# Start-up rework: tensor engine warm-up operands, first weight chunk split into quarters, first activation table, and the conditioning SiLU moved into the first feed-forward

A Trainium2 kernel in raw Bass, reviewed for correctness before it was run.

## The reference

~~~python
import math
import jax, jax.numpy as jnp
from jax import lax
import numpy as np
D_MODEL = 1024
BATCH = 1
SEQ = 256
DEPTH = 2
MIX_WIDTH = D_MODEL
ATT_WIDTH = MIX_WIDTH // 2
FOURIER_WIDTH = MIX_WIDTH - ATT_WIDTH
N_HEADS = 8
HEAD_DIM = ATT_WIDTH // (2 * N_HEADS)
V_HEAD_DIM = 2 * HEAD_DIM
N_FGROUPS = 4
FGROUP_DIM = FOURIER_WIDTH // N_FGROUPS
IN_COLS = 3 * ATT_WIDTH + FOURIER_WIDTH
D_FF = ((8 * D_MODEL + 3 * 256 - 1) // (3 * 256)) * 256
Q_BLOCK = 128
LN_EPS = 1e-5
SUBLN_EPS = 1e-5
ALPHA = (2.0 * DEPTH) ** 0.25
BETA = (8.0 * DEPTH) ** -0.25
LAMBDA_STD = 0.1
def layer_norm(x, g, b):
    x32 = x.astype(jnp.float32)
    mu = jnp.mean(x32, axis=-1, keepdims=True)
    var = jnp.mean(jnp.square(x32 - mu), axis=-1, keepdims=True)
    return ((x32 - mu) * lax.rsqrt(var + LN_EPS) * g + b).astype(x.dtype)
def lambda_init_fn(layer_idx):
    return 0.8 - 0.6 * math.exp(-0.3 * layer_idx)
def diff_attention(q, k, v, lam, lam_init, subln_g):
    B, S = q.shape[0], q.shape[1]
    nb = S // Q_BLOCK
    slopes = jnp.exp2(-8.0 * jnp.arange(1, N_HEADS + 1, dtype=jnp.float32) / N_HEADS)
    kpos = jnp.arange(S, dtype=jnp.float32)
    scale = HEAD_DIM ** -0.5
    qb = q.reshape(B, nb, Q_BLOCK, N_HEADS, 2, HEAD_DIM).transpose(1, 0, 2, 3, 4, 5)
    starts = jnp.arange(nb, dtype=jnp.float32) * Q_BLOCK
    def block(args):
        qi, start = args
        s = jnp.einsum('bqhcd,bkhcd->bhcqk', qi, k).astype(jnp.float32) * scale
        qpos = start + jnp.arange(Q_BLOCK, dtype=jnp.float32)
        dist = jnp.abs(qpos[:, None] - kpos[None, :])
        s = s - slopes[:, None, None, None] * dist[None, None]
        p = jax.nn.softmax(s, axis=-1)
        a = p[:, :, 0] - lam * p[:, :, 1]
        o = jnp.einsum('bhqk,bkhd->bqhd', a.astype(v.dtype), v).astype(jnp.float32)
        o = o * lax.rsqrt(jnp.mean(jnp.square(o), axis=-1, keepdims=True) + SUBLN_EPS)
        o = o * subln_g * (1.0 - lam_init)
        return o.astype(v.dtype)
    out = lax.map(block, (qb, starts))
    return out.transpose(1, 0, 2, 3, 4).reshape(B, S, N_HEADS * V_HEAD_DIM)
def fourier_mix(u, w_f, b_f):
    B, S = u.shape[0], u.shape[1]
    ug = u.reshape(B, S, N_FGROUPS, FGROUP_DIM).astype(jnp.float32)
    f = jnp.fft.fft(ug, axis=3, norm='ortho')
    f = jnp.fft.fft(f, axis=1, norm='ortho').real.astype(u.dtype)
    y = jnp.einsum('bsgc,gcd->bsgd', f, w_f)
    return y.reshape(B, S, FOURIER_WIDTH) + b_f
def swiglu(h, w_gu, w_down):
    gu = jnp.einsum('bsd,df->bsf', h, w_gu)
    g, up = gu[..., :D_FF], gu[..., D_FF:]
    return jnp.einsum('bsf,fd->bsd', jax.nn.silu(g) * up, w_down)
def first_inputs(seed: int = 0) -> dict:
    key = jax.random.key(seed)
    ks = jax.random.split(key, 16)
    f32 = jnp.float32
    nrm = lambda k, shape: jax.random.normal(k, shape, f32)
    return {
        'x': nrm(ks[0], (BATCH, SEQ, D_MODEL)),
        'ln_in_g': 1.0 + 0.01 * nrm(ks[1], (D_MODEL,)),
        'ln_in_b': 0.01 * nrm(ks[2], (D_MODEL,)),
        'w_in': nrm(ks[3], (DEPTH, D_MODEL, IN_COLS)) * D_MODEL ** -0.5,
        'lam_params': LAMBDA_STD * nrm(ks[4], (DEPTH, 4, HEAD_DIM)),
        'subln_g': 1.0 + 0.01 * nrm(ks[5], (DEPTH, V_HEAD_DIM)),
        'w_f': nrm(ks[6], (DEPTH, N_FGROUPS, FGROUP_DIM, FGROUP_DIM)) * FGROUP_DIM ** -0.5,
        'b_f': 0.01 * nrm(ks[7], (DEPTH, FOURIER_WIDTH)),
        'w_o': nrm(ks[8], (DEPTH, MIX_WIDTH, D_MODEL)) * (MIX_WIDTH ** -0.5 * BETA),
        'ln1_g': 1.0 + 0.01 * nrm(ks[9], (DEPTH, D_MODEL)),
        'ln1_b': 0.01 * nrm(ks[10], (DEPTH, D_MODEL)),
        'w_gu': nrm(ks[11], (DEPTH, D_MODEL, 2 * D_FF)) * D_MODEL ** -0.5,
        'w_down': nrm(ks[12], (DEPTH, D_FF, D_MODEL)) * (D_FF ** -0.5 * BETA),
        'ln2_g': 1.0 + 0.01 * nrm(ks[13], (DEPTH, D_MODEL)),
        'ln2_b': 0.01 * nrm(ks[14], (DEPTH, D_MODEL)),
    }
def first_block(x, ln_in_g, ln_in_b, w_in, lam_params, subln_g, w_f, b_f, w_o,
              ln1_g, ln1_b, w_gu, w_down, ln2_g, ln2_b):
    B, S = x.shape[0], x.shape[1]
    h = layer_norm(x, ln_in_g, ln_in_b)
    for l in range(DEPTH):
        lam_init = lambda_init_fn(l)
        proj = jnp.einsum('bsd,de->bse', h, w_in[l])
        q = proj[..., :ATT_WIDTH].reshape(B, S, N_HEADS, 2, HEAD_DIM)
        k = proj[..., ATT_WIDTH:2 * ATT_WIDTH].reshape(B, S, N_HEADS, 2, HEAD_DIM)
        v = proj[..., 2 * ATT_WIDTH:3 * ATT_WIDTH].reshape(B, S, N_HEADS, V_HEAD_DIM)
        u = proj[..., 3 * ATT_WIDTH:]
        lp = lam_params[l].astype(jnp.float32)
        lam = jnp.exp(jnp.sum(lp[0] * lp[1])) - jnp.exp(jnp.sum(lp[2] * lp[3])) + lam_init
        a = diff_attention(q, k, v, lam, lam_init, subln_g[l])
        f = fourier_mix(u, w_f[l], b_f[l])
        mix = jnp.einsum('bse,ed->bsd', jnp.concatenate([a, f], axis=-1), w_o[l])
        h = layer_norm(ALPHA * h + mix, ln1_g[l], ln1_b[l])
        h = layer_norm(ALPHA * h + swiglu(h, w_gu[l], w_down[l]), ln2_g[l], ln2_b[l])
    return h
DEPTH_2 = 1
N_ATTN_HEADS = 8
HEAD_DIM_2 = 64
ATTN_WIDTH = N_ATTN_HEADS * HEAD_DIM_2
N_CONV_GROUPS = 8
CONV_GROUP_DIM = 64
CONV_WIDTH = N_CONV_GROUPS * CONV_GROUP_DIM
CONV_KSIZE = 3
D_FF_2 = 2816
N_SUBLAYERS = 3
N_MOD = 3
EPS = 1e-6
FFN_RES_WEIGHT = 0.5
MIX_IN_WIDTH = 3 * CONV_WIDTH + 3 * ATTN_WIDTH + 2 * D_MODEL
def rmsnorm(x, g):
    xf = x.astype(jnp.float32)
    inv = lax.rsqrt(jnp.mean(xf * xf, axis=-1, keepdims=True) + EPS)
    return (xf * inv).astype(x.dtype) * g
def modulate(x, shift, scale):
    return x * (1 + scale[:, None, :]) + shift[:, None, :]
def swiglu_2(x, w_gu, w_down):
    g, u = jnp.split(x @ w_gu, 2, axis=-1)
    return (jax.nn.silu(g) * u) @ w_down
def short_conv(b_gate, c_gate, xin, conv_w):
    v = c_gate * xin
    S = v.shape[1]
    vp = jnp.pad(v, ((0, 0), (CONV_KSIZE - 1, 0), (0, 0)))
    y = conv_w[0] * vp[:, 0:S, :]
    for k in range(1, CONV_KSIZE):
        y = y + conv_w[k] * vp[:, k:k + S, :]
    return b_gate * y
def stick_breaking_attention(q, k, v):
    S = q.shape[2]
    scale = HEAD_DIM_2 ** -0.5
    qf = q.astype(jnp.float32)
    kf = k.astype(jnp.float32)
    vf = v.astype(jnp.float32)
    outs = []
    for i in range(S // Q_BLOCK):
        start = i * Q_BLOCK
        end = start + Q_BLOCK
        q_blk = qf[:, :, start:end, :]
        k_c = kf[:, :, :end, :]
        v_c = vf[:, :, :end, :]
        z = jnp.einsum('bhqd,bhkd->bhqk', q_blk, k_c) * scale
        t_pos = start + jnp.arange(Q_BLOCK)
        s_pos = jnp.arange(end)
        valid = s_pos[None, :] < t_pos[:, None]
        sp = jnp.where(valid, jax.nn.softplus(z), 0.0)
        rem = lax.cumsum(sp, axis=3, reverse=True) - sp
        log_a = jax.nn.log_sigmoid(z) - rem
        a = jnp.where(valid, jnp.exp(log_a), 0.0)
        outs.append(jnp.einsum('bhqk,bhkd->bhqd', a, v_c))
    return jnp.concatenate(outs, axis=2).astype(q.dtype)
def mixer(u, w_mix_in, b_merge, conv_w, w_conv_out, w_attn_out, w_out):
    B, S, _ = u.shape
    proj = u @ w_mix_in
    idx = [CONV_WIDTH, 2 * CONV_WIDTH, 3 * CONV_WIDTH,
           3 * CONV_WIDTH + ATTN_WIDTH, 3 * CONV_WIDTH + 2 * ATTN_WIDTH,
           3 * CONV_WIDTH + 3 * ATTN_WIDTH, 3 * CONV_WIDTH + 3 * ATTN_WIDTH + D_MODEL]
    cb, cc, cx, q, k, v, ga, gb = jnp.split(proj, idx, axis=-1)
    ya = short_conv(cb, cc, cx, conv_w) @ w_conv_out
    def heads(t):
        return t.reshape(B, S, N_ATTN_HEADS, HEAD_DIM_2).transpose(0, 2, 1, 3)
    o = stick_breaking_attention(heads(q), heads(k), heads(v))
    o = o.transpose(0, 2, 1, 3).reshape(B, S, ATTN_WIDTH)
    yb = o @ w_attn_out
    merged = jax.nn.sigmoid(ga + b_merge[0]) * ya + jax.nn.sigmoid(gb + b_merge[1]) * yb
    return merged @ w_out
def second_inputs(seed: int = 0) -> dict:
    key = jax.random.key(seed)
    ks = jax.random.split(key, 24)
    f32 = jnp.float32
    L, D = DEPTH_2, D_MODEL
    def nrm(k, shape, s):
        return jax.random.normal(k, shape, f32) * s
    return {
        "x": nrm(ks[0], (BATCH, SEQ, D), 1.0),
        "c": nrm(ks[1], (BATCH, D), 1.0),
        "w_ada": nrm(ks[2], (L, D, N_SUBLAYERS * N_MOD * D), 0.5 * D ** -0.5),
        "b_ada": nrm(ks[3], (L, N_SUBLAYERS * N_MOD * D), 0.02),
        "norm1_g": 1.0 + nrm(ks[4], (L, D), 0.02),
        "ffn1_w_gu": nrm(ks[5], (L, D, 2 * D_FF_2), D ** -0.5),
        "ffn1_w_down": nrm(ks[6], (L, D_FF_2, D), D_FF_2 ** -0.5),
        "norm2_g": 1.0 + nrm(ks[7], (L, D), 0.02),
        "w_mix_in": nrm(ks[8], (L, D, MIX_IN_WIDTH), D ** -0.5),
        "b_merge": nrm(ks[9], (L, 2, D), 0.02),
        "conv_w": nrm(ks[10], (L, CONV_KSIZE, CONV_WIDTH), CONV_KSIZE ** -0.5),
        "w_conv_out": nrm(ks[11], (L, CONV_WIDTH, D), CONV_WIDTH ** -0.5),
        "w_attn_out": nrm(ks[12], (L, ATTN_WIDTH, D), ATTN_WIDTH ** -0.5),
        "w_out": nrm(ks[13], (L, D, D), D ** -0.5),
        "norm3_g": 1.0 + nrm(ks[14], (L, D), 0.02),
        "ffn2_w_gu": nrm(ks[15], (L, D, 2 * D_FF_2), D ** -0.5),
        "ffn2_w_down": nrm(ks[16], (L, D_FF_2, D), D_FF_2 ** -0.5),
        "final_g": 1.0 + nrm(ks[17], (D,), 0.02),
    }
def second_block(x, c, w_ada, b_ada, norm1_g, ffn1_w_gu, ffn1_w_down, norm2_g,
              w_mix_in, b_merge, conv_w, w_conv_out, w_attn_out, w_out,
              norm3_g, ffn2_w_gu, ffn2_w_down, final_g):
    B = x.shape[0]
    c_act = jax.nn.silu(c)
    h = x
    for l in range(DEPTH_2):
        mod = (c_act @ w_ada[l] + b_ada[l]).reshape(B, N_SUBLAYERS, N_MOD, D_MODEL)
        u = modulate(rmsnorm(h, norm1_g[l]), mod[:, 0, 0], mod[:, 0, 1])
        h = h + FFN_RES_WEIGHT * mod[:, 0, 2][:, None, :] * swiglu_2(u, ffn1_w_gu[l], ffn1_w_down[l])
        u = modulate(rmsnorm(h, norm2_g[l]), mod[:, 1, 0], mod[:, 1, 1])
        y = mixer(u, w_mix_in[l], b_merge[l], conv_w[l], w_conv_out[l], w_attn_out[l], w_out[l])
        h = h + mod[:, 1, 2][:, None, :] * y
        u = modulate(rmsnorm(h, norm3_g[l]), mod[:, 2, 0], mod[:, 2, 1])
        h = h + FFN_RES_WEIGHT * mod[:, 2, 2][:, None, :] * swiglu_2(u, ffn2_w_gu[l], ffn2_w_down[l])
    return rmsnorm(h, final_g)
def setup_inputs(seed=0):
    out = dict(first_inputs(seed))
    for name, value in second_inputs(seed + 1).items():
        if name != "x":
            out[name + "_2"] = value
    return out
def reference(
    x, ln_in_g, ln_in_b, w_in, lam_params, subln_g, w_f, b_f, w_o, ln1_g, ln1_b, w_gu, w_down,
    ln2_g, ln2_b, c_2, w_ada_2, b_ada_2, norm1_g_2, ffn1_w_gu_2, ffn1_w_down_2, norm2_g_2,
    w_mix_in_2, b_merge_2, conv_w_2, w_conv_out_2, w_attn_out_2, w_out_2, norm3_g_2,
    ffn2_w_gu_2, ffn2_w_down_2, final_g_2,
):
    x = first_block(
        x, ln_in_g, ln_in_b, w_in, lam_params, subln_g, w_f, b_f, w_o, ln1_g, ln1_b, w_gu,
        w_down, ln2_g, ln2_b,
    )
    return second_block(
        x, c_2, w_ada_2, b_ada_2, norm1_g_2, ffn1_w_gu_2, ffn1_w_down_2, norm2_g_2, w_mix_in_2,
        b_merge_2, conv_w_2, w_conv_out_2, w_attn_out_2, w_out_2, norm3_g_2, ffn2_w_gu_2,
        ffn2_w_down_2, final_g_2,
    )
_drawn_inputs = setup_inputs
def setup_inputs(seed=0):
    import zlib
    import numpy as np
    out = dict(_drawn_inputs(seed))
    spreads = {}
    factors = {'ln_in_g': 4.515,
     'ln_in_b': 3.253,
     'lam_params': 4.548,
     'subln_g': 8.0,
     'b_f': 8.0,
     'ln1_g': 3.511,
     'ln1_b': 3.409,
     'ln2_g': 3.604,
     'ln2_b': 3.498,
     'norm1_g_2': 8.0,
     'norm2_g_2': 7.262,
     'b_merge_2': 8.0,
     'norm3_g_2': 64.0,
     'final_g_2': 7.961,
     'w_attn_out_2': 3.144}
    for name, (base, spread) in spreads.items():
        noise = np.random.default_rng([zlib.crc32(name.encode()), seed]).standard_normal(out[name].shape)
        drawn = base * np.exp(spread * noise) if base else spread * noise
        out[name] = __import__('jax').numpy.asarray(drawn.astype(out[name].dtype))
    for name, factor in factors.items():
        out[name] = (out[name] * factor).astype(out[name].dtype)
    return out
~~~

## The kernel before

This version passed the check below.

Parts that the change does not touch are left out, as marked.

~~~python
import math
from contextlib import ExitStack
import numpy as np
import concourse.bass as bass
from concourse import mybir
F32 = mybir.dt.float32
F32R = mybir.dt.float32r
ALU = mybir.AluOpType
ACT = mybir.ActivationFunctionType
AX_X = mybir.AxisListType.X
P = 128
S = 256
D = 1024
KT = D // P
DEPTH = 2
HEADS = 8
ATT = 512
HD = 32
VD = 64
GROUPS = 4
FF = 2816
FT = FF // (2 * P)
SLOTS = 3
CH = 2048
LAYER_CHUNKS = 8 + 4 + 3 * FT
MIX_CHUNKS = 20 + 2 + 2 + 4
N_CHUNKS = DEPTH * LAYER_CHUNKS + 2 * 3 * FT + MIX_CHUNKS
ADA_COLS = 384
ADA_TILES = 9 * D // ADA_COLS
ADA_STEPS = FT - 3
MODS = 3 * KT
SHIFT_SCALE = 2 * KT
HALF = 512
ALPHA = (2.0 * DEPTH) ** 0.25
LN_EPS = 1e-5
SUBLN_EPS = 1e-5
RMS_EPS = 1e-6
LN1_G, LN1_B, LN2_G, LN2_B, B_F, SUBLN, ONE_MINUS_LI, LAM_INIT, LAM_ROWS = 0, 8, 16, 24, 32, 36, 37, 38, 39
LAYER_COLS = LAM_ROWS + 4 * HD
LNI_G, LNI_B, C_COL, B_ADA, NORM_G, B_MERGE, CONV_W = 0, 8, 16, 24, 96, 120, 136
COMMON_COLS = CONV_W + 12
IDENT, TRI, ONES, MASK, DFT_S, DFT_C, DIST, Q_SCALE = 0, 128, 256, 384, 768, 1024, 1280, 1792
CONST_COLS = Q_SCALE + 4
LN_ROWS, GATE_ROWS, FINAL_ROW = 0, 10, 13
WORK = 10888
COS = S // 2 + 1
HUGE = 3.0e38
V0, V1, Q0, K0, Q1, K1, U0, U1, O0, G0 = 0, 1, 2, 3, 4, 5, 6, 7, 8, 12
def fused_blocks(nc, x, stream, ada, w_f, layer_params, common_params, rows, consts32, out):
    with ExitStack() as ctx:
        def sb(name, shape, dt=F32):
            return ctx.enter_context(nc.sbuf_tensor(name, shape, dt))
        def sem(name):
            return ctx.enter_context(nc.semaphore(name))
# ... lines 55 to 155 left out
        banks = ctx.enter_context(nc.psum_tensor("bank", [P, 8, 512], F32))
        B = [banks[:, i, :] for i in range(8)]
        GATE, UP = banks[:, 0:2, :], banks[:, 2:4, :]
        RES = B[4:8]
        SCORES = B[4:8]
        XT = B[2:6]
        def copy_bank(n):
            return B[0] if n == 5 else B[6]
        raw_landed = [sem(f"raw_landed{i}") for i in range(SLOTS)]
        hi_ready = sem("hi_ready")
        lo_ready = sem("lo_ready")
        chunk_done = sem("chunk_done")
        consts_landed = sem("consts_landed")
        ident_landed = sem("ident_landed")
        common_landed = sem("common_landed")
        first_half_landed = sem("first_half_landed")
        first_half_hi = sem("first_half_hi")
        first_half_lo = sem("first_half_lo")
        x_landed = [sem(f"x_landed{b}") for b in range(4)]
        params_landed = sem("params_landed")
        wf_landed = sem("wf_landed")
        gain_rows_landed = sem("gain_rows_landed")
        gate_rows_landed = sem("gate_rows_landed")
        final_row_landed = sem("final_row_landed")
        ada_landed = sem("ada_landed")
        ada_step = sem("ada_step")
        shifts_reduced = sem("shifts_reduced")
        gates_reduced = sem("gates_reduced")
        ones_ready = sem("ones_ready")
        ada_kept = sem("ada_kept")
        gates_kept = sem("gates_kept")
        gate_sums_kept = sem("gate_sums_kept")
        c_act_ready = sem("c_act_ready")
        mods_step = sem("mods_step")
        proj_evac = sem("proj_evac")
        res_bank = sem("res_bank")
        gated = sem("gated")
        summed = sem("summed")
        bn_done = sem("bn_done")
        moments_ready = sem("moments_ready")
        squares_done = sem("squares_done")
        spread_ready = sem("spread_ready")
        left_done = sem("left_done")
        left_gated = sem("left_gated")
        left_added = sem("left_added")
# ... lines 201 to 291 left out
        FIRST_Z = {0: 0, 1: 1, 2: 2, 3: 3, 5: 4}
        Z_MADE = {0: 0, 1: 3, 2: 6, 3: 9, 4: 12, 5: 12, 6: 15, 7: 20}
        LAST_Z = ((2, 0, S), (2, S, HALF), (3, 0, HALF))
        HALVED = (7, 8)
        CASTS = KT - 2
        def landed(t, j):
            return 16 * (t + (j // SLOTS + 1))
        MIX_T = (DEPTH * LAYER_CHUNKS + 3 * FT) // SLOTS
        FFN1_T = DEPTH * LAYER_CHUNKS // SLOTS
        assert LAYER_CHUNKS % SLOTS == 0 and (3 * FT) % SLOTS == 0
        LT = LAYER_CHUNKS // SLOTS
        block = ctx.enter_context(nc.Block())
        @block.sync
        def _(sp):
            for b in range(4):
                sp.dma_start(h[:, b // 2, b % 2 * HALF:(b % 2 + 1) * HALF],
                             x[b // 2 * P:(b // 2 + 1) * P, b % 2 * HALF:(b % 2 + 1) * HALF]).then_inc(x_landed[b], 16)
            sp.dma_start(raw[0][:, 0:CH // 2], stream[0, :, 0:CH // 2]).then_inc(first_half_landed, 16)
            sp.dma_start(raw[0][:, CH // 2:], stream[0, :, CH // 2:]).then_inc(raw_landed[0], 16)
            for s in range(1, SLOTS):
                sp.dma_start(raw[s][:, :], stream[s]).then_inc(raw_landed[s], 16)
            for l in range(DEPTH):
                sp.dma_start(wf[l][:, :, :], w_f[l].rearrange("g c d -> c g d")).then_inc(wf_landed, 16)
            sp.dma_start(c32[:, TRI:], consts32[:, TRI:]).then_inc(consts_landed, 16)
            with sp.Fori(1, N_CHUNKS // SLOTS) as t:
                for s in range(SLOTS):
                    sp.wait_ge(lo_ready, 3 * t + (s - 2))
                    sp.dma_start(raw[s][:, :], stream[bass.ds(3 * t + s, 1)].rearrange("a p n -> (a p) n"))\
                      .then_inc(raw_landed[s], 16)
            for c in range(N_CHUNKS // SLOTS * SLOTS, N_CHUNKS):
                sp.wait_ge(lo_ready, c - 2)
                sp.dma_start(raw[c % SLOTS][:, :], stream[c]).then_inc(raw_landed[c % SLOTS], 16)
            for b in range(4):
                sp.wait_ge(out_ready, b + 1)
# ... lines 326 to 329 left out
        def _(pool):
# ... lines 331 to 367 left out
            nc.gpsimd.memset(neg_half, -0.5).then_inc(neg_half_ready, 1)
            nc.gpsimd.memset(ones_r[:, :].bitcast(F32), 1.0).then_inc(ones_ready, 1)
            pool.wait_ge(neg_half_ready, 1)
            inverse_root(0)
            pool.wait_ge(raw_landed[1], 16)
            load_gain_rows(0)
            for l in range(DEPTH):
# ... lines 375 to 399 left out
        def _(pe):
# ... lines 401 to 447 left out
            def entry_projection(t, j, pair, n_in):
                if n_in == 5:
                    pe.wait_ge(first_full_ready, back(5) + 1)
                pe.wait_ge(lo_ready, 3 * t + (j + 1))
                wh, wl = chunk(w_hi, j % SLOTS, KT), chunk(w_lo, j % SLOTS, KT)
                for k in range(KT):
                    high_row(n_in, k)
                    for part in (wh, wl):
                        for n in range(2):
                            nc.tensor.matmul(pair[:, n, 0:S], part[:, k, n * P:(n + 1) * P], x_hi[:, k, :],
                                             start=k == 0 and part is wh, stop=False, skip_group_check=True)
                    low_row(n_in, k)
                    for n in range(2):
                        last = nc.tensor.matmul(pair[:, n, S:2 * S], wh[:, k, n * P:(n + 1) * P], x_lo[:, k, :],
                                                start=False, stop=k == KT - 1, skip_group_check=True)
                last.then_inc(chunk_done, 1)
            def second_projection(t, j, pair):
                wh, wl = chunk(w_hi, j % SLOTS, KT), chunk(w_lo, j % SLOTS, KT)
                pe.wait_ge(hi_ready, 3 * t + (j + 1))
                for k in range(KT):
                    for n in range(2):
                        nc.tensor.matmul(pair[:, n, :], wh[:, k, n * P:(n + 1) * P],
                                         x_parts[:, k, :, :].rearrange("p a n -> p (a n)"), start=k == 0, stop=False,
                                         skip_group_check=True)
                pe.wait_ge(lo_ready, 3 * t + (j + 1))
                for k in range(KT):
                    for n in range(2):
                        last = nc.tensor.matmul(pair[:, n, 0:S], wl[:, k, n * P:(n + 1) * P], x_hi[:, k, :],
                                                start=False, stop=k == KT - 1, skip_group_check=True)
                last.then_inc(chunk_done, 1)
            def token_projection(t, j, banks, c, n):
                if t == 0 and j == V0:
                    pe.wait_ge(first_half_hi, 1)
                else:
                    pe.wait_ge(hi_ready, 3 * t + (j + 1))
                wh, wl = chunk(w_hi, j % SLOTS, 4), chunk(w_lo, j % SLOTS, 4)
                for i in range(4):
                    k = 4 * c + i
                    if t == 0 and j == V0 and k == 1:
                        pe.wait_ge(first_half_hi, 2)
                    if t == 0 and j == V0 and k == 2:
                        pe.wait_ge(hi_ready, 1)
                    high_row(n, k)
                    for m in range(2):
                        nc.tensor.matmul(banks[m][:, :], x_hi[:, k, m * P:(m + 1) * P], wh[:, i, :], start=k == 0,
                                         stop=False, skip_group_check=True)
                    low_row(n, k)
                    for m in range(2):
                        nc.tensor.matmul(banks[m][:, :], x_lo[:, k, m * P:(m + 1) * P], wh[:, i, :], start=False,
                                         stop=False, skip_group_check=True)
                if t == 0 and j == V0:
                    pe.wait_ge(first_half_lo, 1)
                else:
                    pe.wait_ge(lo_ready, 3 * t + (j + 1))
                for i in range(4):
                    k = 4 * c + i
                    if t == 0 and j == V0 and k == 2:
                        pe.wait_ge(lo_ready, 1)
                    for m in range(2):
                        last = nc.tensor.matmul(banks[m][:, :], x_hi[:, k, m * P:(m + 1) * P], wl[:, i, :],
                                                start=False, stop=k == KT - 1, skip_group_check=True)
                last.then_inc(chunk_done, 1)
            def to_residual(t, j, source, first, before=lambda k: None, rows=range(2), banks=range(4), stop=False,
                            part=slice(0, HALF), out=None, done=None):
                xh, xl, tiles = source
                pe.wait_ge(lo_ready, 3 * t + (j + 1))
                wh, wl = chunk(w_hi, j % SLOTS, 2), chunk(w_lo, j % SLOTS, 2)
                for i in rows:
                    k = tiles[i]
                    before(k)
                    for b in banks:
                        cols = slice(b % 2 * HALF + part.start, b % 2 * HALF + part.stop)
                        tokens = slice(b // 2 * P, (b // 2 + 1) * P)
                        last = passes(RES[b][:, part] if out is None else out, wh[:, i, cols], wl[:, i, cols],
                                      xh[:, k, tokens], xl[:, k, tokens], True, first and i == 0, stop and i == 1)
                if done is not None:
                    last.then_inc(done, 1)
# ... lines 525 to 589 left out
                if c == 1:
                    pe.wait_ge(left_summed, HALVED.index(n) + 1)
            def sum_gates(f, pair, free=lambda c: None):
                for c in range(2):
                    free(c)
                    at = SHIFT_SCALE * P + c * HALF
                    nc.tensor.matmul(pair[c][:, :], ones, ada_acc[:, at:at + HALF], start=True, stop=True)\
                        .then_inc(gates_reduced, 1)
            def sum_shifts(f):
                pe.wait_ge(ada_step, KT * ADA_STEPS * (f + 1))
                pe.wait_ge(gate_ready, FT * f + FT)
                for q in range(SHIFT_SCALE):
                    last = nc.tensor.matmul(B[1][:, q:q + 1], ada_acc[:, q * P:(q + 1) * P], ones[:, 0:1],
                                            start=True, stop=True, skip_group_check=True)
                last.then_inc(shifts_reduced, 1)
            def warm_up(count):
                pe.wait_ge(ones_ready, 1)
                for _ in range(count):
                    nc.tensor.matmul(B[0][:, 0:P], ones_r[:, :], ones_r[:, :], start=True, stop=True,
                                     skip_group_check=True)
            warm_up(30)
            pe.wait_ge(ident_landed, 16)
            for l in range(DEPTH):
                t = LT * l
                def scores(p):
                    for m in range(2):
                        for u in range(4):
                            if p >= 1 and m == 0:
                                pe.wait_ge(biased, 16 * l + 4 * (p - 1) + u + 1)
                            r = HD * u
                            last = nc.tensor.matmul(SCORES[u][:, m * S:(m + 1) * S],
                                                    qT[r:r + HD, p, m * P:(m + 1) * P], kT[r:r + HD, p, :],
                                                    start=True, stop=True, skip_group_check=True)
                            if m == 1:
                                last.then_inc(scores_done, 1)
                def transpose_a(h):
# ... lines 626 to 628 left out
                    for m in range(2):
                        pe.wait_ge(a_ready, 16 * l + (2 * h + m + 1))
                        for kk in range(2):
                            last = nc.tensor.transpose(bank[:, kk * S + m * P:kk * S + (m + 1) * P],
                                                       probs[:, h % 3, 0, m, kk * P:(kk + 1) * P], ident)
                    last.then_inc(aT_done, 1)
                def values(h):
                    pe.wait_ge(aT_ready, 8 * l + (h + 1))
                    bank = B[2 + h // 4]
                    for m in range(2):
                        at = m * S + h % 4 * VD
                        for kk in range(2):
                            last = nc.tensor.matmul(bank[:, at:at + VD], aT_s[:, h % 2, kk, m * P:(m + 1) * P],
                                                    v_s[:, kk, h * VD:(h + 1) * VD], start=kk == 0, stop=kk == 1,
                                                    skip_group_check=True)
# ... lines 644 to 682 left out
                def mixed_tile(k):
                    if k >= 4:
                        pe.wait_ge(mix_f_ready, 4 * l + (k - 3))
                    else:
                        pe.wait_ge(mix_a_ready, 2 * l + (k // 2 + 1))
                def mixed_row(i, tile, banks=range(4)):
                    to_residual(t, O0 + i, (mix_hi, mix_lo, (tile - tile % 2, tile - tile % 2 + 1)), i == 0,
                                mixed_tile, rows=(tile % 2,), banks=banks,
# ... lines 691 to 773 left out
            EV = 8 * DEPTH
# ... lines 775 to 867 left out
        def _(act):
            def split(t, j, first=False):
                act.wait_ge(raw_landed[j % SLOTS], landed(t, j))
                if not first:
                    act.wait_ge(chunk_done, 3 * t + (j - 2))
                nc.scalar.activation(w_hi[j % SLOTS][:, :], raw[j % SLOTS][:, :], ACT.Copy).then_inc(hi_ready, 1)
            def split_half(t, j, half):
                cols = slice(half * (CH // 2), (half + 1) * (CH // 2))
                if half == 0:
                    act.wait_ge(raw_landed[j % SLOTS], landed(t, j))
                    act.wait_ge(chunk_done, 3 * t + (j - 2))
                last = nc.scalar.activation(w_hi[j % SLOTS][:, cols], raw[j % SLOTS][:, cols], ACT.Copy)
                if half == 1:
                    last.then_inc(hi_ready, 1)
            def input_full(n, gain, shift, ks=range(KT)):
                for k in ks:
                    act.wait_ge(transposed, 4 * back(n) + k // 2 + 1)
# ... lines 885 to 893 left out
                    if k >= CASTS:
                        act.wait_ge(x_full_ready, 7 * back(n) + k)
                        nc.scalar.activation(x_hi[:, k, :], x_full[:, k % 4, :], ACT.Copy).then_inc(last_hi_ready, 1)
            def first_scaled(n):
                if n < 4:
# ... lines 899 to 912 left out
            def sums_of_squares(n, banks=range(4)):
                for b in banks:
                    cols = slice(b % 2 * HALF, (b % 2 + 1) * HALF)
                    if b == 3 and n in HALVED:
                        act.wait_ge(left_summed, HALVED.index(n) + 1)
                        nc.scalar.activation(z[:, 1, HALF:HALF + S], h[:, 1, HALF:HALF + S], ACT.Square,
                                             scale=D ** -0.5, accum_out=left_square).then_inc(left_squared, 1)
                        cols = slice(HALF + S, D)
                    if n == 5:
                        act.wait_ge(h_ready, 4 * 4 + b + 1)
# ... lines 923 to 926 left out
            def ffn(t, j, f, final=False):
                def gate_rest_out(t, j):
                    act.wait_ge(chunk_done, 3 * t + (j + 1))
                    nc.scalar.activation(gate_rest.rearrange("p (a n) -> p a n", a=2), GATE[:, :, S:2 * S], ACT.Copy)\
                        .then_inc(gate_rest_kept, 1)
                def silu(n):
                    act.wait_ge(gate_ready, n + 1)
                    act.wait_ge(hidden_ready, n)
                    nc.scalar.activation(gate_act, gate_rest, ACT.Silu).then_inc(silu_done, 1)
                def up_rest_out(t, j, n):
                    act.wait_ge(chunk_done, 3 * t + (j + 2))
                    act.wait_ge(hidden_ready, n)
                    nc.scalar.activation(up_sum.rearrange("p (a n) -> p a n", a=2), UP[:, :, S:2 * S], ACT.Copy)\
                        .then_inc(up_rest_kept, 1)
                def hidden_hi(n, out=hid_hi):
                    act.wait_ge(hidden_ready, n + 1)
                    nc.scalar.activation(out[:, :, :].rearrange("p k n -> p (k n)"), hidden, ACT.Copy)\
                        .then_inc(hid_hi_ready, 1)
                def step(t, j, n):
                    gate_rest_out(t, j)
                    split(t, j + 3)
                    silu(n)
                    up_rest_out(t, j, n)
                    split(t, j + 4)
                    act.wait_ge(chunk_done, 3 * t + (j + 3))
                    hidden_hi(n)
                    split(t, j + 5)
                gate_rest_out(t, j)
                split(t, j + 3)
                act.wait_ge(gate_ready, FT * f + 1)
                nc.scalar.activation(gate_act, gate_rest, ACT.Silu).then_inc(silu_done, 1)
                act.wait_ge(chunk_done, 3 * t + (j + 2))
                nc.scalar.activation(up_sum.rearrange("p (a n) -> p a n", a=2), UP[:, :, S:2 * S], ACT.Copy)\
                    .then_inc(up_rest_kept, 1)
                split(t, j + 4)
                hidden_hi(FT * f)
                gate_rest_out(t, j + 2)
                split(t, j + 5)
                silu(FT * f + 1)
                up_rest_out(t, j + 2, FT * f + 1)
                split(t, j + 6)
                act.wait_ge(chunk_done, 3 * t + (j + 5))
                hidden_hi(FT * f + 1)
                split(t, j + 7)
                with act.Fori(0, FT - 3) as i:
                    step(t + i, j + 5, FT * f + i + 2)
                t = t + (FT - 3)
# ... lines 974 to 977 left out
                if not final:
                    split(t, j + 9)
                hidden_hi(FT * f + (FT - 1), hid_hi2)
            def keep_gate_sums(f, pair):
                if f > 0:
                    act.wait_ge(gates_kept, 2 * f)
                for c in range(2):
                    act.wait_ge(gates_reduced, 2 * f + c + 1)
                    nc.scalar.activation(gate_sums[:, c * HALF:(c + 1) * HALF], pair[c][:, :], ACT.Copy)\
                        .then_inc(gate_sums_kept, 1)
            def layer_columns(l, gain, shift):
                return lambda k: lp[l][:, gain + k:gain + k + 1], lambda k: lp[l][:, shift + k:shift + k + 1]
            def modulation_columns(i):
                return lambda k: gains[:, i, k:k + 1], lambda k: mods[:, MODS * i + k:MODS * i + k + 1]
            act.dma_start(c32[:, 0:TRI], consts32[:, 0:TRI]).then_inc(ident_landed, 16)
            act.dma_start(cp[:, :], common_params).then_inc(common_landed, 16)
            act.wait_ge(common_landed, 16)
            nc.scalar.activation(c_act[:, :], cp[:, C_COL:C_COL + KT], ACT.Silu).then_inc(c_act_ready, 1)
            first_scaled(0)
            act.wait_ge(first_half_landed, 16)
            nc.scalar.activation(w_hi[0][:, 0:CH // 4], raw[0][:, 0:CH // 4], ACT.Copy).then_inc(first_half_hi, 1)
            for l in range(DEPTH):
                t = LT * l
                def keep_tokens(j, out):
                    act.wait_ge(chunk_done, 3 * t + (j + 1))
                    for m in range(2):
                        nc.scalar.activation(out[:, m, :], B[m][:, :], ACT.Copy).then_inc(proj_evac, 1)
                def keep_fourier(j):
                    f = j - U0
                    act.wait_ge(chunk_done, 3 * t + (j + 1))
                    nc.scalar.activation(u_s[:, 2 * f:2 * f + 2, :], B[1][:, :].rearrange("p (g n) -> p g n", g=2),
                                         ACT.Copy).then_inc(proj_evac, 1)
                def keep_query(j):
                    act.wait_ge(chunk_done, 3 * t + (j + 1))
                    for n in range(2):
                        k, bank = (n, B[2]) if j == Q0 else (n + 2, B[0])
                        last = nc.scalar.activation(qT[:, k, :], bank[:, n * S:(n + 1) * S], ACT.Copy,
                                                    scale=c32[:, Q_SCALE + k:Q_SCALE + k + 1])
                    last.then_inc(proj_evac, 1)
                def keep_key(j):
                    act.wait_ge(chunk_done, 3 * t + (j + 1))
                    half, bank = (0, B[3]) if j == K0 else (1, B[0])
                    nc.scalar.activation(kT[:, 2 * half:2 * half + 2, :],
                                         bank[:, :].rearrange("p (m n) -> p m n", m=2), ACT.Copy)\
                        .then_inc(proj_evac, 1)
                def keep_tables(l, pair):
                    for c in range(2):
                        act.wait_ge(tables_done, 2 * l + c + 1)
                        nc.scalar.activation(tables[:, c, :], pair[c][:, :], ACT.Copy).then_inc(tables_kept, 1)
                def exps(h, maps=range(2)):
                    for c in maps:
# ... lines 1029 to 1034 left out
                def keep_aT(h):
                    bank = B[3] if h < 4 else B[0]
                    act.wait_ge(aT_done, 8 * l + (h + 1))
                    if h >= 2:
                        act.wait_ge(o_done, 8 * l + (h - 1))
                    nc.scalar.activation(aT_s[:, h % 2, :, :].rearrange("p k n -> p (k n)"), bank[:, :], ACT.Copy)\
                        .then_inc(aT_ready, 1)
                def keep_spectrum(f):
                    act.wait_ge(spectrum_done, 2 * l + f + 1)
                    nc.scalar.activation(spectrum[:, f, :], B[f][:, :], ACT.Copy).then_inc(spectrum_kept, 1)
                def keep_cosines(f):
                    act.wait_ge(y_done, 2 * l + f + 1)
                    bank = B[2] if f == 0 else B[0]
                    nc.scalar.activation(cosines[:, 2 * f:2 * f + 2, :],
                                         bank[:, :].rearrange("p (g n) -> p g n", g=2)[:, :, 0:COS], ACT.Copy)\
                        .then_inc(cosines_kept, 1)
                def mix_fourier(g):
                    act.wait_ge(y_full_ready, 4 * l + (g + 1))
                    nc.scalar.activation(mix_hi[:, 4 + g, :], y_full[:, g % 2, :], ACT.Copy).then_inc(mix_f_hi, 1)
                def head_squares(f):
                    act.wait_ge(o_done, 8 * l + 4 * f + 4)
                    nc.scalar.activation(on_s[:, f, :, :].rearrange("p m n -> p (m n)"), B[2 + f][:, :], ACT.Square)\
                        .then_inc(osq_done, 1)
                def mix_attention(f):
                    act.wait_ge(onT_done, 2 * l + (f + 1))
                    nc.scalar.activation(mix_hi[:, 2 * f:2 * f + 2, :],
                                         B[2 + f][:, :].rearrange("p (e n) -> p e n", e=2), ACT.Copy,
                                         scale=subg).then_inc(mix_a_hi, 1)
                if l == 0:
                    columns = (lambda k: cp[:, LNI_G + k:LNI_G + k + 1], lambda k: cp[:, LNI_B + k:LNI_B + k + 1])
                else:
                    columns = layer_columns(l - 1, LN2_G, LN2_B)
                    first_scaled(2 * l)
                    split(t, 1)
                if l == 0:
                    input_full(0, *columns, range(0, 2))
                    nc.scalar.activation(w_hi[0][:, CH // 4:CH // 2], raw[0][:, CH // 4:CH // 2], ACT.Copy)\
                        .then_inc(first_half_hi, 1)
                    act.wait_ge(raw_landed[0], 16)
                    nc.scalar.activation(w_hi[0][:, CH // 2:], raw[0][:, CH // 2:], ACT.Copy).then_inc(hi_ready, 1)
                input_full(2 * l, *columns, range(2 if l == 0 else 0, KT // 2))
                if l == 0:
                    split(t, 1, first=True)
                input_full(2 * l, *columns, range(KT // 2, KT))
                split(t, 2, first=l == 0)
                act.wait_ge(params_landed, 16 * DEPTH)
                split(t, 3)
                act.wait_ge(lam_step, 2 * l + 2)
                nc.scalar.activation(lam_exp, lam_sum, ACT.Exp).then_inc(lam_exp_ready, 1)
                keep_tokens(V1, v_s)
                split(t, 4)
                if l == 0:
                    keep_tables(0, B[6:8])
                act.wait_ge(consts_landed, 16)
                keep_query(Q0)
                split(t, 5)
                keep_key(K0)
                split(t, 6)
                exps(0)
# ... lines 1094 to 1157 left out
            for j in range(6):
                act.wait_ge(chunk_done, 3 * t + j + 1)
                bank = (B[2 + j % 2] if j < 4 else B[j % 2])[:, :].rearrange("p (m n) -> p m n", m=2)
                if j < 2:
                    if j == 1:
                        for m in range(2):
                            nc.scalar.activation(v_mix[:, m, :], B[m][:, :], ACT.Copy).then_inc(proj_evac, 1)
                    split(t, j + 3)
                    continue
                if j % 2 == 0:
                    out, scale = qT[:, j - 2:j, :], VD ** -0.5
                else:
                    out, scale = kT[:, j - 3:j - 1, :], 1.0
                nc.scalar.activation(out, bank, ACT.Copy, scale=scale).then_inc(proj_evac, 1)
                split(t, j + 3)
            def log1p_exp(h):
# ... lines 1174 to 1182 left out
            def soft_round(h):
                act.wait_ge(soft_raw, h + 1)
                if h >= 2:
                    act.wait_ge(rem_done, h - 1)
                nc.scalar.activation(soft_hi[h % 2], soft[h % 3], ACT.Copy).then_inc(soft_hi_ready, 1)
            def exp_a(h):
                act.wait_ge(log_a_ready, h + 1)
                nc.scalar.activation(log_a[:, h % 4, :], log_a[:, h % 4, :], ACT.Exp).then_inc(a_exp_ready, 1)
            def heads_hi(p):
                act.wait_ge(o2_done, 2 * p + 2)
                nc.scalar.activation(mix_hi[:, p, :], B[6 + p % 2][:, 0:S], ACT.Copy).then_inc(o2_hi, 1)
            def conv_round(n):
                act.wait_ge(conv_step, 4 * n + 4)
                nc.scalar.activation(mix_hi[:, 4 + n, :], conv_y[:, n, :], ACT.Copy).then_inc(conv_hi, 1)
            nc.scalar.preload_act_table_set("natural_log_exp_and_others")
            for c in range(7):
# ... lines 1199 to 1254 left out
        def _(dve):
            def split(t, j):
                dve.wait_ge(hi_ready, 3 * t + (j + 1))
                nc.vector.tensor_tensor(w_lo[j % SLOTS][:, :], raw[j % SLOTS][:, :],
                                        w_hi[j % SLOTS][:, :].bitcast(F32), ALU.subtract).then_inc(lo_ready, 1)
            def split_part(t, j, first, end):
                cols = slice(first * (CH // 4), end * (CH // 4))
                dve.wait_ge(hi_ready, 3 * t + (j + 1))
                last = nc.vector.tensor_tensor(w_lo[j % SLOTS][:, cols], raw[j % SLOTS][:, cols],
                                               w_hi[j % SLOTS][:, cols].bitcast(F32), ALU.subtract)
# ... lines 1265 to 1304 left out
            LEFT, RIGHT = slice(HALF, HALF + S), slice(HALF + S, D)
# ... lines 1306 to 1405 left out
            def ffn(t, j, f, with_ada, final=False):
# ... lines 1407 to 1425 left out
                def ada_tile(i):
                    a = ADA_STEPS * f + i
                    acc = ada_acc[:, bass.ds(ADA_COLS * i, ADA_COLS)]
                    dve.wait_ge(ada_landed, 16 * a + 16)
                    nc.vector.tensor_scalar(acc, ada_raw[:, 0, :], c_act[:, 0:1], None, ALU.mult).then_inc(ada_step, 1)
                    for k in range(1, KT):
                        dve.wait_ge(ada_step, KT * a + k)
                        nc.vector.scalar_tensor_tensor(acc, ada_raw[:, k, :], c_act[:, k:k + 1], acc, ALU.mult,
                                                       ALU.add).then_inc(ada_step, 1)
                def step(t, j, n, i):
# ... lines 1436 to 1443 left out
                        ada_tile(i)
                gate_summed(FT * f)
                split(t, j + 3)
                after_up(FT * f, first=True)
                split(t, j + 4)
                hidden_lo(FT * f)
                gate_summed(FT * f + 1)
                split(t, j + 5)
                after_up(FT * f + 1)
                split(t, j + 6)
                dve.wait_ge(chunk_done, 3 * t + (j + 5))
                hidden_lo(FT * f + 1)
                split(t, j + 7)
                if f > 0:
                    keep_gates(f - 1)
                with dve.Fori(0, FT - 3) as i:
                    step(t + i, j + 5, FT * f + i + 2, i)
                t = t + (FT - 3)
                gate_summed(FT * f + (FT - 1))
                split(t, j + 8)
                after_up(FT * f + (FT - 1))
                if not final:
                    split_part(t, j + 9, 0, 1)
                hidden_lo(FT * f + (FT - 1), hid_hi2, hid_lo2)
                if not final:
                    split_part(t, j + 9, 1, 4)
            for b in range(4):
                dve.wait_ge(x_landed[b], 16)
                layer_stats(0, b)
                if b == 2:
                    first_offset(0)
            for l in range(DEPTH):
                t = LT * l
                layer_scaled(2 * l)
                if l == 0:
                    dve.wait_ge(common_landed, 16)
                    first_row(0, cp[:, LNI_G:LNI_G + 1], cp[:, LNI_B:LNI_B + 1])
                    input_split(0, range(1, KT // 2))
                    dve.wait_ge(first_half_hi, 2)
                    nc.vector.tensor_tensor(w_lo[0][:, 0:CH // 2], raw[0][:, 0:CH // 2],
                                            w_hi[0][:, 0:CH // 2].bitcast(F32), ALU.subtract).then_inc(first_half_lo, 1)
                    dve.wait_ge(hi_ready, 1)
                    nc.vector.tensor_tensor(w_lo[0][:, CH // 2:], raw[0][:, CH // 2:],
                                            w_hi[0][:, CH // 2:].bitcast(F32), ALU.subtract).then_inc(lo_ready, 1)
                    input_split(0, range(KT // 2, KT))
                    split(t, 1)
                else:
                    keep_shifts(l - 1)
                    first_row(2 * l, lp[l - 1][:, LN2_G:LN2_G + 1], lp[l - 1][:, LN2_B:LN2_B + 1])
                    input_split(2 * l, range(1, KT // 2))
                    split(t, 1)
                    input_split(2 * l, range(KT // 2, KT))
                split(t, 2)
                split(t, 3)
                dve.wait_ge(common_landed, 16)
                dve.wait_ge(c_act_ready, 1)
                dve.wait_ge(params_landed, 16 * DEPTH)
                lam_rows = lp[l][:, LAM_ROWS:LAM_ROWS + 4 * HD]
                nc.vector.tensor_tensor(lam_prod, lam_rows[:, 0:2 * HD], lam_rows[:, 2 * HD:4 * HD], ALU.mult)\
                    .then_inc(lam_step, 1)
                dve.wait_ge(lam_step, 2 * l + 1)
                nc.vector.reduce_sum(lam_sum, lam_prod.rearrange("p (a n) -> p a n", a=2), AX_X)\
                    .then_inc(lam_step, 1)
                nc.vector.tensor_scalar(subg, lp[l][:, SUBLN:SUBLN + 1], lp[l][:, ONE_MINUS_LI:ONE_MINUS_LI + 1],
                                        math.sqrt(VD), ALU.mult, ALU.mult)
                def add_bias(h):
                    for c in range(2):
                        u = 2 * (h % 2) + c
                        dve.wait_ge(scores_done, 16 * l + 2 * h + c + 1)
                        if h >= 3:
                            dve.wait_ge(aT_done, 8 * l + (h - 2))
# ... lines 1515 to 1531 left out
                def fold(f):
                    g = slice(2 * f, 2 * f + 2)
                    dve.wait_ge(proj_evac, 8 * l + 7 + f)
                    dve.wait_ge(o_done, 8 * l + 8)
# ... lines 1536 to 1836 left out
def kernel(**inputs):
# ... lines 1838 to 1888 left out
    ins = [nc.dram_tensor(k, v.shape, mybir.dt.from_np(v.dtype), kind="ExternalInput").ap() for k, v in arrays.items()]
    out = nc.dram_tensor("out", (S, D), F32, kind="ExternalOutput").ap()
# ... lines 1891 to 1894 left out
~~~

## The change

The change shortens the head of the kernel. The tensor engine warms its clock on striped values written into `z`, then on pieces of `x` as they land, so it stays busy until the real work starts. The first weight chunk is rounded in four quarters, so that each contraction row of the first projection can start as soon as its own quarter is ready. The SiLU of the conditioning vector moves to the first feed-forward, where the SiLU table is already in use, and the exp table set is preloaded in its place.

~~~diff
--- before.py
+++ after.py
@@ -181,8 +181,9 @@
         ada_step = sem("ada_step")
         shifts_reduced = sem("shifts_reduced")
         gates_reduced = sem("gates_reduced")
         ones_ready = sem("ones_ready")
+        stripes_ready = sem("stripes_ready")
         ada_kept = sem("ada_kept")
         gates_kept = sem("gates_kept")
         gate_sums_kept = sem("gate_sums_kept")
         c_act_ready = sem("c_act_ready")
@@ -485,8 +486,10 @@
                     k = 4 * c + i
                     if t == 0 and j == V0 and k == 1:
                         pe.wait_ge(first_half_hi, 2)
                     if t == 0 and j == V0 and k == 2:
+                        pe.wait_ge(first_half_hi, 3)
+                    if t == 0 and j == V0 and k == 3:
                         pe.wait_ge(hi_ready, 1)
                     high_row(n, k)
                     for m in range(2):
                         nc.tensor.matmul(banks[m][:, :], x_hi[:, k, m * P:(m + 1) * P], wh[:, i, :], start=k == 0,
@@ -601,14 +604,17 @@
                 for q in range(SHIFT_SCALE):
                     last = nc.tensor.matmul(B[1][:, q:q + 1], ada_acc[:, q * P:(q + 1) * P], ones[:, 0:1],
                                             start=True, stop=True, skip_group_check=True)
                 last.then_inc(shifts_reduced, 1)
-            def warm_up(count):
-                pe.wait_ge(ones_ready, 1)
+            def warm_up(count, tile):
                 for _ in range(count):
-                    nc.tensor.matmul(B[0][:, 0:P], ones_r[:, :], ones_r[:, :], start=True, stop=True,
+                    nc.tensor.matmul(B[0][:, 0:P], tile[:, 0:P], tile[:, 0:P], start=True, stop=True,
                                      skip_group_check=True)
-            warm_up(30)
+            pe.wait_ge(stripes_ready, 4)
+            warm_up(6, z[:, 1, :])
+            for b in range(3):
+                pe.wait_ge(x_landed[b], 16)
+                warm_up(3, h[:, b // 2, b % 2 * HALF:])
             pe.wait_ge(ident_landed, 16)
             for l in range(DEPTH):
                 t = LT * l
                 def scores(p):
@@ -954,8 +960,11 @@
                 gate_rest_out(t, j)
                 split(t, j + 3)
                 act.wait_ge(gate_ready, FT * f + 1)
                 nc.scalar.activation(gate_act, gate_rest, ACT.Silu).then_inc(silu_done, 1)
+                if f == 0:
+                    act.wait_ge(common_landed, 16)
+                    nc.scalar.activation(c_act[:, :], cp[:, C_COL:C_COL + KT], ACT.Silu).then_inc(c_act_ready, 1)
                 act.wait_ge(chunk_done, 3 * t + (j + 2))
                 nc.scalar.activation(up_sum.rearrange("p (a n) -> p a n", a=2), UP[:, :, S:2 * S], ACT.Copy)\
                     .then_inc(up_rest_kept, 1)
                 split(t, j + 4)
@@ -989,14 +998,22 @@
                 return lambda k: lp[l][:, gain + k:gain + k + 1], lambda k: lp[l][:, shift + k:shift + k + 1]
             def modulation_columns(i):
                 return lambda k: gains[:, i, k:k + 1], lambda k: mods[:, MODS * i + k:MODS * i + k + 1]
             act.dma_start(c32[:, 0:TRI], consts32[:, 0:TRI]).then_inc(ident_landed, 16)
+            nc.scalar.preload_act_table_set("exp_and_others")
+            act.wait_ge(x_landed[0], 16)
             act.dma_start(cp[:, :], common_params).then_inc(common_landed, 16)
-            act.wait_ge(common_landed, 16)
-            nc.scalar.activation(c_act[:, :], cp[:, C_COL:C_COL + KT], ACT.Silu).then_inc(c_act_ready, 1)
+            def first_quarter(q):
+                cols = slice(q * (CH // 4), (q + 1) * (CH // 4))
+                if q == 0:
+                    act.wait_ge(first_half_landed, 16)
+                elif q == 2:
+                    act.wait_ge(raw_landed[0], 16)
+                nc.scalar.activation(w_hi[0][:, cols], raw[0][:, cols], ACT.Copy)\
+                    .then_inc(hi_ready if q == 3 else first_half_hi, 1)
             first_scaled(0)
-            act.wait_ge(first_half_landed, 16)
-            nc.scalar.activation(w_hi[0][:, 0:CH // 4], raw[0][:, 0:CH // 4], ACT.Copy).then_inc(first_half_hi, 1)
+            first_quarter(0)
+            first_quarter(1)
             for l in range(DEPTH):
                 t = LT * l
                 def keep_tokens(j, out):
                     act.wait_ge(chunk_done, 3 * t + (j + 1))
@@ -1066,16 +1083,16 @@
                     columns = layer_columns(l - 1, LN2_G, LN2_B)
                     first_scaled(2 * l)
                     split(t, 1)
                 if l == 0:
-                    input_full(0, *columns, range(0, 2))
-                    nc.scalar.activation(w_hi[0][:, CH // 4:CH // 2], raw[0][:, CH // 4:CH // 2], ACT.Copy)\
-                        .then_inc(first_half_hi, 1)
-                    act.wait_ge(raw_landed[0], 16)
-                    nc.scalar.activation(w_hi[0][:, CH // 2:], raw[0][:, CH // 2:], ACT.Copy).then_inc(hi_ready, 1)
-                input_full(2 * l, *columns, range(2 if l == 0 else 0, KT // 2))
-                if l == 0:
+                    act.wait_ge(common_landed, 16)
+                    input_full(0, *columns, range(0, 3))
+                    first_quarter(2)
+                    input_full(0, *columns, range(3, 4))
+                    first_quarter(3)
                     split(t, 1, first=True)
+                else:
+                    input_full(2 * l, *columns, range(0, KT // 2))
                 input_full(2 * l, *columns, range(KT // 2, KT))
                 split(t, 2, first=l == 0)
                 act.wait_ge(params_landed, 16 * DEPTH)
                 split(t, 3)
@@ -1455,8 +1472,10 @@
                 hidden_lo(FT * f + 1)
                 split(t, j + 7)
                 if f > 0:
                     keep_gates(f - 1)
+                if f == 0:
+                    dve.wait_ge(c_act_ready, 1)
                 with dve.Fori(0, FT - 3) as i:
                     step(t + i, j + 5, FT * f + i + 2, i)
                 t = t + (FT - 3)
                 gate_summed(FT * f + (FT - 1))
@@ -1466,8 +1485,10 @@
                     split_part(t, j + 9, 0, 1)
                 hidden_lo(FT * f + (FT - 1), hid_hi2, hid_lo2)
                 if not final:
                     split_part(t, j + 9, 1, 4)
+            for i, value in enumerate((1.37, -0.61, 2.9, -1.13)):
+                nc.vector.memset(z[:, 1, i:P:4], value).then_inc(stripes_ready, 1)
             for b in range(4):
                 dve.wait_ge(x_landed[b], 16)
                 layer_stats(0, b)
                 if b == 2:
@@ -1495,9 +1516,8 @@
                     input_split(2 * l, range(KT // 2, KT))
                 split(t, 2)
                 split(t, 3)
                 dve.wait_ge(common_landed, 16)
-                dve.wait_ge(c_act_ready, 1)
                 dve.wait_ge(params_landed, 16 * DEPTH)
                 lam_rows = lp[l][:, LAM_ROWS:LAM_ROWS + 4 * HD]
                 nc.vector.tensor_tensor(lam_prod, lam_rows[:, 0:2 * HD], lam_rows[:, 2 * HD:4 * HD], ALU.mult)\
                     .then_inc(lam_step, 1)
~~~

## The check

The check is the build for the chip, then a run in the instruction-level simulator with its race detector on. The run must end, and the outputs must be finite and agree with the reference within bounds. The ways it can end:

A. it passes
B. a data race: two accesses to the same memory (SBUF, PSUM or DRAM) that nothing orders, a PSUM bank conflict among them
C. a semaphore race: a wait that different increments can meet, or an increment or clear that is not ordered with a wait and can change what the wait sees
D. deadlock or hang: instructions wait on each other for ever, whether the build finds the cycle, the simulator stops, or the run times out
E. NaN or inf turns up in an output or on the way
F. wrong values: finite, but they differ from the reference by more than the check allows
G. a read of memory that was never written or still holds another tile's data, or an access out of bounds
H. the build refuses the kernel: no space, an operand or instruction that the hardware rules do not allow, or a check of the builder such as low-precision accumulation
I. the chip stops the program with an error

## The review, before the run

**Warm-up operands (highest risk).** The old warm-up read `ones_r`, a constant. The new one reads `z[:, 1, 0:128]` six times, then `h[:, 0, 0:128]`, `h[:, 0, 512:640]` and `h[:, 1, 0:128]` three times each.

Read after write is covered. The four memsets `z[:, 1, i:P:4]` fill all 128 columns, each increments `stripes_ready`, and PE waits for 4. `x_landed[0..2]` covers the pieces of `h`. No unwritten column is read.

The other direction is not covered. `z` is a live buffer: bank b of the normalised input sits at `z[:, b // 2, b % 2 * HALF:...]`, so `z[:, 1, 0:128]` lies in bank 2. `FIRST_Z` and `Z_MADE` (0, then 3 for n = 1) suggest that ACT makes banks 0 and 1 and DVE makes three pieces for the input norm, bank 2 among them. `layer_scaled(0)` therefore overwrites the stripes.

What could order the six PE reads before that write?
- The warm-up matmuls carry no `then_inc`.
- DVE waits on `x_landed`, and the scaling must follow Pool's `inverse_root(0)`. Pool's visible waits there are on its own memset and, later, on a DMA. Neither depends on PE.
- PE's first useful signal is `transposed`. It comes after PE has consumed `z`, so it cannot precede the write.

No chain runs from PE's warm-up to DVE's overwrite. In time they are probably far apart: six small fp32 matmuls against the arrival of all of `x` plus its statistics. A detector that follows semaphores still sees an unordered read and write. The surrounding code guards this direction elsewhere, for example `act.wait_ge(chunk_done, 3 * t + (j - 2))` before `w_hi` is reused.

The reads of `h` carry the same doubt if an engine rewrites `h` before it has waited on PE; that code is not shown.

**`ones_r`.** PE no longer waits on `ones_ready`. Any later use of `ones_r` would still follow `inverse_root(0)`, which comes after the memset in Pool's order and feeds the normalised input PE needs. Safe.

**PSUM.** Warm-up writes only `B[0]`, with `start=True, stop=True`. Nobody reads it, and later PE writes to it are in order. Both operands are F32, so the dtypes match.

**First chunk.** A quarter is 512 columns, one row of `chunk(w_hi, 0, 4)`. ACT increments `first_half_hi` for quarters 0, 1 and 2, and `hi_ready` for quarter 3. PE waits for 1, 2, 3 and then `hi_ready` 1 at k = 0, 1, 2, 3. DVE's wait for 2 covers columns 0 to 1023, and its `hi_ready` 1 covers the rest. Quarters 0 and 1 follow `first_half_landed`; quarters 2 and 3 follow `raw_landed[0]`. Counts agree.

**`c_act`.** It is written once, at `f == 0`, after `common_landed`. DVE waits on `c_act_ready` before the `Fori` whose `ada_tile` is its visible reader; later feed-forwards come after that. ACT reaches the SiLU after `chunk_done`, `raw_landed`, `gate_ready` and `common_landed`, none of which needs DVE's loop, so there is no cycle.

**`cp`.** ACT issues the load after `x_landed[0]` and now waits on `common_landed` before `input_full`. DVE keeps its own wait before `first_row`. No deadlock: the load depends only on a DMA from SP.

**Activation table.** The Trainium skill's page "ScalarE: Activation LUTs" says cheap functions such as copy are in every set, so the early copies work under `exp_and_others`. The SiLU moves next to another SiLU.

**Numerics.** The warm-up result is discarded and the rounding arithmetic is unchanged. Neither wrong values nor NaN has a visible source.

**Build.** The stepped slice in the memset is an ordinary free-dimension stride.

The place that deserves the least trust is `warm_up(6, z[:, 1, :])` against the first write of `z` bank 2 by the input norm.

A 0.17, B 0.73, C 0.02, D 0.02, E 0.01, F 0.01, G 0.01, H 0.02, I 0.01

Forecast: B.

## The result

The version failed with a data race.

~~~text
RaceCondition: Single-core race (core 0)
WRITE(z) without proper synchronization with prior op READ(z) which is PE instruction #6, but this WRITE is only synchronized with PE instructions through #0.
Prior Instruction I-304 :  PE Matmult out=[dt.float32@bank_set:[[4096, 128], [1, 128]]] in=[dt.float32@z_set+1024:[[2048, 128], [1, 128]], dt.float32@z_set+1024:[[2048, 128], [1, 128]]] start_tensor_calc=True stop_tensor_calc=True tile_size=(128, 128) tile_position=(0, 0) 
Current Instruction I-6272 : DVE TensorScalarPtr wait:S[inv_root_ready]>=2 out=[dt.float32@z_set+1024:[[2048, 128], [1, 256]]] in=[dt.float32@h_set+1024:[[2048, 128], [1, 256]], dt.float32@small_set+114:[[224, 128], [1, 1]], dt.float32@small_set+119:[[224, 128], [1, 1]]] op0=AluOpType.subtract reverse0=False op1=AluOpType.mult reverse1=False apply_transpose=False is_tensor_scalar_addr=False is_scalar_tensor_tensor=False is_tensor_tensor_scan=False negate_second_output=False  update:S[z_ready]++1
~~~

## The repair

A later version passed the same check. Against the failing version:

~~~diff
--- before.py
+++ after.py
@@ -604,19 +604,19 @@
                 for q in range(SHIFT_SCALE):
                     last = nc.tensor.matmul(B[1][:, q:q + 1], ada_acc[:, q * P:(q + 1) * P], ones[:, 0:1],
                                             start=True, stop=True, skip_group_check=True)
                 last.then_inc(shifts_reduced, 1)
             def warm_up(count, tile):
                 for _ in range(count):
                     nc.tensor.matmul(B[0][:, 0:P], tile[:, 0:P], tile[:, 0:P], start=True, stop=True,
                                      skip_group_check=True)
             pe.wait_ge(stripes_ready, 4)
-            warm_up(6, z[:, 1, :])
+            warm_up(6, tables[:, 0, :])
             for b in range(3):
                 pe.wait_ge(x_landed[b], 16)
                 warm_up(3, h[:, b // 2, b % 2 * HALF:])
             pe.wait_ge(ident_landed, 16)
             for l in range(DEPTH):
                 t = LT * l
                 def scores(p):
                     for m in range(2):
                         for u in range(4):
@@ -1481,19 +1481,19 @@
                 gate_summed(FT * f + (FT - 1))
                 split(t, j + 8)
                 after_up(FT * f + (FT - 1))
                 if not final:
                     split_part(t, j + 9, 0, 1)
                 hidden_lo(FT * f + (FT - 1), hid_hi2, hid_lo2)
                 if not final:
                     split_part(t, j + 9, 1, 4)
             for i, value in enumerate((1.37, -0.61, 2.9, -1.13)):
-                nc.vector.memset(z[:, 1, i:P:4], value).then_inc(stripes_ready, 1)
+                nc.vector.memset(tables[:, 0, i:P:4], value).then_inc(stripes_ready, 1)
             for b in range(4):
                 dve.wait_ge(x_landed[b], 16)
                 layer_stats(0, b)
                 if b == 2:
                     first_offset(0)
             for l in range(DEPTH):
                 t = LT * l
                 layer_scaled(2 * l)
                 if l == 0:
~~~

## Which parts matter

Each of these was run through the same check:

- only the part of the repair at lines 613 to 613 (from `warm_up(6, z[:, 1, :])`) of the failing version: read memory that it had not written, or went out of bounds ("RuntimeError: Attempt to read data for sbuf tensor tables (id: 26) accessed memory that's uninitialized")
- only the part of the repair at lines 1490 to 1490 (from `nc.vector.memset(z[:, 1, i:P:4], value).then_inc(stripes_ready, 1)`) of the failing version: read memory that it had not written, or went out of bounds ("RuntimeError: Attempt to read data for sbuf tensor z (id: 16) accessed memory that's uninitialized")

## Why

**The fault.** The old warm-up read `ones_r`, which no printed line rewrites after Pool's memset. The new one reads the live buffer `z`: `warm_up(6, z[:, 1, :])` uses `tile[:, 0:P]` as both operands, so PE reads `z[:, 1, 0:128]`. The read after write is guarded: `pe.wait_ge(stripes_ready, 4)` follows the four memsets. Nothing guards the write after read.

**The message, number by number.** The prior op reads `z_set+1024:[[2048, 128], [1, 128]]`. A row of `z` is 2048 elements, so offset 1024 is the start of `z[:, 1, :]`, and 128 elements is the warm-up operand.

The current op is a DVE `TensorScalarPtr` that writes 256 elements from the same offset, with `h_set+1024` as input and the ALU operations subtract and multiply. That is the normalisation of `x`. Its extent matches the first entry of `LAST_Z`, `(2, 0, S)`: bank 2, columns 0 to 255. It covers all 128 columns that PE reads.

**Why nothing orders them.** The printed wait on that write is `S[inv_root_ready]>=2`. Before it, DVE has waited on `x_landed[b]`, which DMA increments. Pool's visible wait ahead of `inverse_root(0)` is on its own `neg_half_ready`. The warm-up matmuls have no `then_inc`. So no semaphore that DVE has observed carries news of PE, and the tool says the write is synchronised with PE only through #0 while the read is #6.

**The repair.** Both changed lines move the stripes to `tables[:, 0, :]`: one changes the memset, the other the operand. The part runs show that neither works alone. With only the PE line, PE reads `tables`, which nobody has written. With only the memset line, PE reads `z` before anything has written it. Both stop on uninitialised data, so the two lines are one repair.

It is a cure and not a silencing, because `tables` already has the missing order. ACT overwrites it in `keep_tables` only after `act.wait_ge(tables_done, 2 * l + c + 1)`. By its name and its use with `pair`, PE increments `tables_done` on the matmuls that fill those banks; that line is left out. Those matmuls come after the warm-up in PE's stream, and the Trainium skill's page "TensorE: Matmul & The Clock Gate" says matmuls start and end in program order. So the chain runs from DVE's memset through `stripes_ready` to PE's warm-up reads, and from there through `tables_done` to ACT's write. It also orders the two writers of `tables`.

**What had no part in it.** The repair leaves alone the three warm-ups on `h`, the quartered first chunk, the moved SiLU, the preloaded table set and the later issue of the `cp` load. The repaired version passes with all of them, so none of them fails this check.

**Another way.** A `then_inc` on the last matmul that reads `z`, with a DVE wait before the first write of that bank, would also supply the edge. It would tie the normalisation to the warm-up. Not run.

**Not settled.** The definition of `z`, the body of `layer_scaled` and the producer of `inv_root_ready` are left out. The tool's message supplies the writer and its wait. The runs also do not show how close in time the read and the write came.

## On a chip

Probably only the checker objects: the racing read feeds a product in `B[0]` that, in the printed code, nothing uses before later PE work overwrites it, and the write to `z` is itself correct. The write also needs all of the statistics for its rows, so the six short matmuls would normally be long finished. This rests on the printed code; no run on a chip is shown.

## The review in hindsight

The review was right. The deciding step was to look at the reverse direction after the read after write had been closed by `stripes_ready`: "The warm-up matmuls carry no `then_inc`", followed by a check of the printed waits that stand before DVE's write of `z`. It also placed the stripes correctly in bank 2 and expected DVE to be the writer, which the tool's `z_set+1024` and `DVE TensorScalarPtr` confirm.

One step reached the right conclusion with less evidence than was printed. It argued from `FIRST_Z` and `Z_MADE` that DVE makes three pieces and bank 2 is among them. `LAST_Z = ((2, 0, S), (2, S, HALF), (3, 0, HALF))`, printed beside them, lists three pieces that begin with exactly the 256 columns in the report.

The doubt about the `h` reads was left open because the code is not shown. The repaired version keeps those reads and passes, so that doubt is closed as far as this check goes.

## What to carry to other kernels

When a scratch or warm-up read is moved from a constant to a working buffer, check the next writer of that buffer as well as the writer of the data. The reader needs a semaphore path to an overwrite by another engine, even when its result is thrown away and the two seem far apart in time. When looking for a buffer to borrow, look for one whose next writer already waits on a later signal from the same reading engine, and check that this signal is raised by an instruction that cannot complete before the read has. Move the fill and the read together: in this case each half alone read memory that was never written.
